# Reworked start-up of the trunk: meta-token and frame transposes, gain slot, first normalisation and the copy of h

A Trainium2 kernel in raw Bass, reviewed for correctness before it was run.

## The reference

~~~python
import jax, jax.numpy as jnp
from jax import lax
import numpy as np
D_MODEL = 1024
BATCH = 1
SEQ = 512
DEPTH = 2
CHUNK = 64
N_META = 16
D_FF = 4 * D_MODEL
EPS = 1e-5
CONV_DIM = D_MODEL // 2
CONV_WIDTH = 31
POOL_DIM = D_MODEL // 2
POOL_WINDOWS = (2, 4, 8, 16)
POOL_GROUP = POOL_DIM // len(POOL_WINDOWS)
EVEN_IN = 2 * CONV_DIM + POOL_DIM
EVEN_MIX = CONV_DIM + POOL_DIM
GLA_HEADS = 4
GLA_DK = D_MODEL // 2
GLA_DV = D_MODEL
GLA_HK = GLA_DK // GLA_HEADS
GLA_HV = GLA_DV // GLA_HEADS
GLA_GATE_RANK = 16
GLA_GATE_NORM = 16.0
ODD_IN = 2 * GLA_DK + 2 * GLA_DV + GLA_GATE_RANK
N_EVEN = (DEPTH + 1) // 2
N_ODD = DEPTH // 2
kernel_name = "hybrid_conv_pool_gla_trunk"
def rms_norm(x, g):
    xf = x.astype(jnp.float32)
    y = xf * lax.rsqrt(jnp.mean(xf * xf, axis=-1, keepdims=True) + EPS)
    return (y * g.astype(jnp.float32)).astype(x.dtype)
def layer_norm(x, g, b):
    xf = x.astype(jnp.float32)
    mu = jnp.mean(xf, axis=-1, keepdims=True)
    xc = xf - mu
    y = xc * lax.rsqrt(jnp.mean(xc * xc, axis=-1, keepdims=True) + EPS)
    return (y * g.astype(jnp.float32) + b.astype(jnp.float32)).astype(x.dtype)
def causal_depthwise_conv(u, w, b):
    c = u.shape[-1]
    lhs = jnp.pad(u, ((0, 0), (CONV_WIDTH - 1, 0), (0, 0)))
    out = lax.conv_general_dilated(
        lhs, w[:, None, :].astype(u.dtype), window_strides=(1,), padding="VALID",
        dimension_numbers=("NWC", "WIO", "NWC"), feature_group_count=c)
    return out + b.astype(u.dtype)
def trailing_mean_minus_self(u, window):
    L = u.shape[1]
    uf = u.astype(jnp.float32)
    csum = jnp.cumsum(uf, axis=1)
    cpad = jnp.pad(csum, ((0, 0), (1, 0), (0, 0)))
    lower = jnp.pad(cpad[:, :L - window + 1], ((0, 0), (window - 1, 0), (0, 0)))
    count = jnp.minimum(jnp.arange(L) + 1, window).astype(jnp.float32)[None, :, None]
    return ((csum - lower) / count - uf).astype(u.dtype)
def conv_pool_mixer(h, w_in, conv_w, conv_b, ln_g, ln_b, pool_w, pool_scale, w_out):
    bsz, L, _ = h.shape
    z = h @ w_in
    a_in, p_in = z[..., :2 * CONV_DIM], z[..., 2 * CONV_DIM:]
    a = a_in[..., :CONV_DIM] * jax.nn.sigmoid(a_in[..., CONV_DIM:])
    a = causal_depthwise_conv(a, conv_w, conv_b)
    a = jax.nn.silu(layer_norm(a, ln_g, ln_b))
    groups = [trailing_mean_minus_self(p_in[..., i * POOL_GROUP:(i + 1) * POOL_GROUP], w)
              for i, w in enumerate(POOL_WINDOWS)]
    p = jnp.stack(groups, axis=2)
    p = jnp.einsum("blgc,gcd->blgd", p, pool_w).reshape(bsz, L, POOL_DIM) * pool_scale
    return jnp.concatenate([a, p], axis=-1) @ w_out
def gla_mixer(h, w_in, gate_w2, gate_b, head_g, w_out):
    bsz, L, _ = h.shape
    z = h @ w_in
    split_at = np.cumsum([GLA_DK, GLA_DK, GLA_DV, GLA_DV]).tolist()
    q, k, v, g, r = jnp.split(z, split_at, axis=-1)
    log_a = jax.nn.log_sigmoid((r @ gate_w2 + gate_b).astype(jnp.float32)) / GLA_GATE_NORM
    pad = (-L) % CHUNK
    n_chunks = (L + pad) // CHUNK
    def to_chunks(t, hd):
        t = jnp.pad(t.astype(jnp.float32), ((0, 0), (pad, 0), (0, 0)))
        return t.reshape(bsz, n_chunks, CHUNK, GLA_HEADS, hd).transpose(1, 0, 3, 2, 4)
    qc = to_chunks(q * (GLA_HK ** -0.5), GLA_HK)
    kc = to_chunks(k, GLA_HK)
    vc = to_chunks(v, GLA_HV)
    lac = to_chunks(log_a, GLA_HK)
    cum = jnp.cumsum(lac, axis=3)
    total = cum[:, :, :, -1]
    k_dec = kc * jnp.exp(total[:, :, :, None, :] - cum)
    def step(state, inp):
        q_i, k_i, v_i, tot_i = inp
        state = jnp.exp(tot_i)[..., None] * state + jnp.einsum("bhck,bhcv->bhkv", k_i, v_i)
        o_i = jnp.einsum("bhck,bhkv->bhcv", q_i, state)
        return state, o_i
    s0 = jnp.zeros((bsz, GLA_HEADS, GLA_HK, GLA_HV), jnp.float32)
    _, o = lax.scan(step, s0, (qc, k_dec, vc, total))
    o = o.transpose(1, 0, 3, 2, 4).reshape(bsz, n_chunks * CHUNK, GLA_HEADS, GLA_HV)[:, pad:]
    o = rms_norm(o, head_g).reshape(bsz, L, GLA_DV)
    o = o * jax.nn.silu(g.astype(jnp.float32))
    return o.astype(h.dtype) @ w_out
def squared_relu_mlp(u, w1, w2):
    a = jax.nn.relu(u @ w1)
    return (a * a) @ w2
def setup_inputs(seed: int = 0) -> dict:
    key = jax.random.key(seed)
    ks = jax.random.split(key, 21)
    f32 = jnp.float32
    nrm = lambda k, shape, scale: jax.random.normal(k, shape, f32) * scale
    return {
        "x": nrm(ks[0], (BATCH, SEQ, D_MODEL), 1.0),
        "meta_tokens": nrm(ks[1], (N_META, D_MODEL), 1.0),
        "mix_norm_g": 1.0 + nrm(ks[2], (DEPTH, D_MODEL), 0.02),
        "ffn_norm_g": 1.0 + nrm(ks[3], (DEPTH, D_MODEL), 0.02),
        "ffn_w1": nrm(ks[4], (DEPTH, D_MODEL, D_FF), D_MODEL ** -0.5),
        "ffn_w2": nrm(ks[5], (DEPTH, D_FF, D_MODEL), D_FF ** -0.5),
        "cp_w_in": nrm(ks[6], (N_EVEN, D_MODEL, EVEN_IN), D_MODEL ** -0.5),
        "cp_conv_w": nrm(ks[7], (N_EVEN, CONV_WIDTH, CONV_DIM), CONV_WIDTH ** -0.5),
        "cp_conv_b": nrm(ks[8], (N_EVEN, CONV_DIM), 0.02),
        "cp_ln_g": 1.0 + nrm(ks[9], (N_EVEN, CONV_DIM), 0.02),
        "cp_ln_b": nrm(ks[10], (N_EVEN, CONV_DIM), 0.02),
        "cp_pool_w": nrm(ks[11], (N_EVEN, len(POOL_WINDOWS), POOL_GROUP, POOL_GROUP), POOL_GROUP ** -0.5),
        "cp_pool_scale": 1.0 + nrm(ks[12], (N_EVEN, POOL_DIM), 0.02),
        "cp_w_out": nrm(ks[13], (N_EVEN, EVEN_MIX, D_MODEL), EVEN_MIX ** -0.5),
        "gla_w_in": nrm(ks[14], (N_ODD, D_MODEL, ODD_IN), D_MODEL ** -0.5),
        "gla_gate_w2": nrm(ks[15], (N_ODD, GLA_GATE_RANK, GLA_DK), GLA_GATE_RANK ** -0.5),
        "gla_gate_b": nrm(ks[16], (N_ODD, GLA_DK), 0.02),
        "gla_head_g": 1.0 + nrm(ks[17], (N_ODD, GLA_HV), 0.02),
        "gla_w_out": nrm(ks[18], (N_ODD, GLA_DV, D_MODEL), GLA_DV ** -0.5),
        "final_norm_g": 1.0 + nrm(ks[19], (D_MODEL,), 0.02),
    }
def reference(x, meta_tokens, mix_norm_g, ffn_norm_g, ffn_w1, ffn_w2, cp_w_in, cp_conv_w,
              cp_conv_b, cp_ln_g, cp_ln_b, cp_pool_w, cp_pool_scale, cp_w_out, gla_w_in,
              gla_gate_w2, gla_gate_b, gla_head_g, gla_w_out, final_norm_g):
    bsz = x.shape[0]
    meta = jnp.broadcast_to(meta_tokens[None].astype(x.dtype), (bsz, N_META, D_MODEL))
    h = jnp.concatenate([meta, x], axis=1)
    for i in range(DEPTH):
        j = i // 2
        u = rms_norm(h, mix_norm_g[i])
        if i % 2 == 0:
            h = h + conv_pool_mixer(u, cp_w_in[j], cp_conv_w[j], cp_conv_b[j], cp_ln_g[j],
                                    cp_ln_b[j], cp_pool_w[j], cp_pool_scale[j], cp_w_out[j])
        else:
            h = h + gla_mixer(u, gla_w_in[j], gla_gate_w2[j], gla_gate_b[j], gla_head_g[j],
                              gla_w_out[j])
        u = rms_norm(h, ffn_norm_g[i])
        h = h + squared_relu_mlp(u, ffn_w1[i], ffn_w2[i])
    return rms_norm(h[:, N_META:], final_norm_g)
_drawn_inputs = setup_inputs
def setup_inputs(seed=0):
    import zlib
    import numpy as np
    out = dict(_drawn_inputs(seed))
    spreads = {}
    factors = {'cp_conv_b': 3.287,
     'cp_ln_g': 5.285,
     'cp_ln_b': 5.55,
     'cp_pool_scale': 4.45,
     'gla_gate_b': 8.0,
     'gla_head_g': 31.512,
     'final_norm_g': 8.083,
     'ffn_norm_g': 4.63}
    for name, (base, spread) in spreads.items():
        noise = np.random.default_rng([zlib.crc32(name.encode()), seed]).standard_normal(out[name].shape)
        drawn = base * np.exp(spread * noise) if base else spread * noise
        out[name] = __import__('jax').numpy.asarray(drawn.astype(out[name].dtype))
    for name, factor in factors.items():
        out[name] = (out[name] * factor).astype(out[name].dtype)
    return out
~~~

## The kernel before

This version passed the check below.

Parts that the change does not touch are left out, as marked.

~~~python
from contextlib import ExitStack
import concourse.bass as bass
from concourse import mybir
F32 = mybir.dt.float32
F32R = mybir.dt.float32r
ALU = mybir.AluOpType
ACT = mybir.ActivationFunctionType
P = 128
EPS = 1e-5
META = 16
SEQ = 512
TOK = META + SEQ
D = 1024
KD = D // P
FF = 4 * D
FBLK = FF // D
CONV = 512
CT = CONV // P
TAPS = 31
PG = 4
WMAX = 16
HEADS = 4
DK = 512
HK = DK // HEADS
DV = 1024
HV = DV // HEADS
RANK = 16
LOW = 2 * META
STACK = 2 * LOW
GATE_NORM = 16.0
CHUNK = 64
NCH = SEQ // CHUNK + 1
TT = SEQ // P
NS = 4
BANK = 512
SPLIT = TOK // 2
C0 = BANK - SPLIT
FLIP0 = BANK - META - 2 * P
PE_TAPS = [(2, t) for t in range(12)] + [(3, t) for t in range(31)]
DIAGS = 8
MIX_BEFORE = 10
OUT_MEAN, OUT_VAR = 3, 5
CONV_STEP, POOL_STEP, PD_STEP, MIX_STEP, OUT_STEP = 20, 2, 2, (2, 2, 1, 0), 4
V_MIX, V_FFN, V_FIN = 0, 2 * KD, 4 * KD
V_CB = V_FIN + KD
V_LG, V_LB, V_PS, V_GB = V_CB + CT, V_CB + 2 * CT, V_CB + 3 * CT, V_CB + 4 * CT
V_HG = V_GB + DK // P
NV = V_HG + HV // P
B_GLU, B_POOL = 0, CT
B_OUTP = B_POOL + 2
B_OUTC = B_OUTP + 2
B_F0 = B_OUTC + 2
B_V = B_F0 + 8 * FBLK
B_K, B_Q, B_G = B_V + 4, B_V + 6, B_V + 8
B_OUT1 = B_G + 4
B_F1 = B_OUT1 + 4
NB = B_F1 + 8 * FBLK
PAIRS = [KD // 2] * (FBLK - 1) + [KD // 2 - 1]
PARTS = [4] * (FBLK - 1) + [5]
HALF = TOK // 2
E1, T1, T2, O1, O2, T3, T4, E2 = range(8)
U_A11, U_A12, U_S1, U_S2, U_S3, U_S4, U_A22 = range(7)
UNIT = KD // 2 * P
def pair_block(b):
    first = B_F1 if b >= B_F1 else B_F0
    fb, r = divmod(b - first, 8)
    return 0 <= fb < FBLK and 4 <= r < 4 + PAIRS[fb]
GROUPS = [0]
for _b in range(NB):
    GROUPS.append(GROUPS[-1] + (4 if pair_block(_b) else 2))
FB_GROUPS = GROUPS[B_F0 + 8] - GROUPS[B_F0]
def group(n):
    return GROUPS[n // 2] + n % 2
def plan_slots():
    order = [("gain",), ("xm",)] + [("x", i) for i in range(KD // 2)]
    for c in range(CT):
        order += [("glu", 2 * c)] + [("vec",)] * (c == 0)
        order += [("glu", 2 * c + 1), ("h", 2 * c), ("h", 2 * c + 1)]
    order += [("conv", 2)] + [("p", g) for g in range(PG)]
    order += [("mix", 0), ("mix", 1), ("conv", 3), ("mix", 2), ("mix", 3)]
    order += [("outp", k) for k in range(OUT_MEAN)] + [("mean",)]
    order += [("outp", k) for k in range(OUT_MEAN, OUT_VAR)] + [("var",)]
    order += [("outp", k) for k in range(OUT_VAR, KD)] + [("outc", k) for k in range(KD)]
    slot = {}
    def add(names):
        for n in names:
            slot[n] = len(slot)
    def ffn(layer, norm):
        for fb in range(FBLK):
            last = layer == 1 and fb == FBLK - 1
# ... lines 91 to 116 left out
SLOT = plan_slots()
# ... lines 118 to 145 left out
def build_trunk(nc, x, meta_tokens, mix_norm_g, ffn_norm_g, ffn_w1, ffn_w2, cp_w_in, cp_conv_w,
                cp_conv_b, cp_ln_g, cp_ln_b, cp_pool_w, cp_pool_scale, cp_w_out, gla_w_in,
                gla_gate_w2, gla_gate_b, gla_head_g, gla_w_out, final_norm_g, out):
    with ExitStack() as ctx:
        def sb(name, shape, dt=F32, stack=ctx):
            return stack.enter_context(nc.sbuf_tensor(name, shape, dt))
        def sem(name):
            return ctx.enter_context(nc.semaphore(name))
        ps = ctx.enter_context(nc.psum_tensor("ps", [P, NS, 2 * BANK], F32))
# ... lines 155 to 237 left out
        logd = o[:, :, :].rearrange("p k t -> p (k t)")[:, 0:HEADS * TOK].rearrange(
            "p (h t) -> p h t", h=HEADS)
        o_sq = relu[:, :, :].rearrange("p a t -> p (a t)")[:, 0:KD * P].rearrange(
            "p (m h t) -> p m h t", m=HV // P, h=HEADS)
        r_raw, r_normed = act2[0:STACK, 0, :], relu[0:STACK, 0, :]
        work = [relu[:, 0, :], relu[:, 1, :], act2[:, 0, :], act2[:, 1, :]]
        conv_sum, centred_sq_sum = h_sq[:, 0, :], h_sq[:, 1, :]
        x_normed = h[:, :, :].rearrange("p k t -> p (k t)")[:, 0:TT * D].rearrange(
            "p (j d) -> p j d", d=D)
        meta_normed = relu[0:META, :, :].rearrange("p a t -> p (a t)")[:, 0:D]
        squares = conv[:, :, :].rearrange("p c t -> p (c t)")[:, 0:D]
        u_meta = sq_sum[:, 0:KD * META].rearrange("p (k t) -> p k t", t=META)
        head_diag = act2[:, 0, 0:SEQ].rearrange("p (h t) -> p h t", h=HEADS)
        x_loaded = [sem(f"x_loaded{i}") for i in range(TT)]
        x_squared = sem("x_squared")
        x_std = sem("x_std")
        x_normed_ready = sem("x_normed_ready")
        u_meta_lo_ready = sem("u_meta_lo_ready")
        u_meta_hi_ready = sem("u_meta_hi_ready")
        first_loaded = sem("first_loaded")
        gain_loaded = sem("gain_loaded")
        meta_loaded = sem("meta_loaded")
        vec_loaded = sem("vec_loaded")
        small_loaded = sem("small_loaded")
        raw_loaded = [sem(f"raw_loaded{i}") for i in range(2)]
        consts = sem("consts")
        filled_n = sem("filled")
        evac = [sem(f"evac{i}") for i in range(NS)]
# ... lines 266 to 325 left out
        N_CONST = 14
        def filled(eng, n):
            eng.wait_ge(filled_n, n + 1)
        def evacuated(eng, n):
            eng.wait_ge(evac[n % NS], n // NS + 1)
        GATE_PARTS = [(0, 2, 0, P), (2, 4, 0, P), (0, 4, P, 2 * P), (4, 6, 0, 2 * P), (0, 6, 2 * P, 3 * P),
                      (6, 7, 0, 3 * P), (0, 4, 3 * P, SEQ), (4, 7, 3 * P, SEQ), (7, 8, 0, SEQ)]
        GATE_AT = {2: (0,), 4: (1, 2), 6: (3, 4), 7: (5, 6, 7)}
# ... lines 334 to 339 left out
        FULL = (0, TOK)
        FRAMES = (META, TOK)
        HALVES = [(META + SEQ // 2 * i, META + SEQ // 2 * (i + 1)) for i in range(2)]
        def pcols(tokens):
            return (C0, C0 + TOK) if tokens == FULL else (0, tokens[1] - tokens[0])
        def slot_ap(n, tokens=FULL, rows=P):
            a, b = pcols(tokens)
            return ps[0:rows, n % NS, a:b]
# ... lines 348 to 419 left out
        def pair_hi(layer, fb, p, g):
# ... lines 421 to 427 left out
            src, hi, _ = pair_group(layer, fb, p, g)
            act.activation(hi, src, ACT.Copy).then_inc(w_hi_ready, 1)
        def pair_lo(layer, fb, p, g):
            dve = nc.vector
            pair_group_freed(dve, layer, fb, p - 1, g)
            dve.wait_ge(w_hi_ready, GROUPS[pair_raw(layer, fb, p)] + g + 1)
            src, hi, lo = pair_group(layer, fb, p, g)
            dve.tensor_tensor(lo, src, hi.bitcast(F32), ALU.subtract).then_inc(w_lo_ready, 1)
        def pair_sums(layer, fb, p):
            dve = nc.vector
# ... lines 438 to 458 left out
        def _(sp):
            x_v = x[0].rearrange("(j p) d -> p j d", p=P)
            def load_x(j):
                sp.dma_start(xin[:, j, :], x_v[:, j, :]).then_inc(x_loaded[j], 16)
            def reusable(b):
                if b >= 2:
                    sp.wait_ge(w_lo_ready, GROUPS[b - 1])
            def load(b, src):
                reusable(b)
                sp.dma_start(raw[:, b % 2, :].rearrange("p (k n) -> p k n", n=src.shape[2]), src)\
# ... lines 469 to 533 left out
        def _(pool):
# ... lines 535 to 541 left out
            pool.memset(ones_1[:, :], 1.0).then_inc(consts, 1)
            pool.memset(eps[:, :], EPS).then_inc(consts, 1)
            pool.memset(conv_in[:, :, 0:TAPS - 1], 0.0).then_inc(consts, 1)
            pool.memset(win[:, :, 0:WMAX], 0.0).then_inc(consts, 1)
# ... lines 546 to 551 left out
        def _(act):
            def prep(norm, k, n, tokens):
# ... lines 554 to 560 left out
                if t >= 2:
                    act.wait_ge(sq_sum_ready, t - 1)
                act.activation(h_sq[:, k % 2, a:b], h[:, k, a:b], ACT.Square).then_inc(h_sq_ready, 1)
            def stat(norm, tokens):
                n = SLOT["stat", norm]
                filled(act, n)
                act.activation(std[:, tokens[0]:tokens[1]], slot_ap(n, tokens), ACT.Sqrt,
                               bias=eps[:, :]).then_inc(evac[n % NS], 1)
            def tstat():
                n = SLOT["tstat", 2]
                filled(act, n)
                act.activation(std_tok[:, 0:TT], ps[:, n % NS, 0:TT], ACT.Sqrt, bias=eps[:, :])\
                   .then_inc(evac[n % NS], 1)
            act.dma_start(xmeta[:, :], meta_tokens).then_inc(meta_loaded, 16)
            act.dma_start(gain_rows[:, :], mix_norm_g.rearrange("l (k p) -> (l k) p", p=P))\
               .then_inc(gain_loaded, 16)
            act.wait_ge(consts, N_CONST)
            act.activation(std_head[:, 0:1], eps[:, :], ACT.Sqrt)
            act.wait_ge(meta_loaded, 16)
            act.activation(meta_normed, xmeta[:, :], ACT.Square, accum_out=ms_tok[0:META, TT:TT + 1])\
               .then_inc(x_squared, 1)
            act.wait_ge(x_squared, 1)
            act.activation(std_tok[0:META, TT:TT + 1], ms_tok[0:META, TT:TT + 1], ACT.Sqrt,
                           bias=eps[0:META, :], scale=1.0 / D).then_inc(x_std, 1)
            for j in range(TT):
                act.wait_ge(x_loaded[j], 16)
                act.activation(squares, xin[:, j, :], ACT.Square, accum_out=ms_tok[:, j:j + 1])\
                   .then_inc(x_squared, 1)
                act.wait_ge(x_squared, j + 2)
                act.activation(std_tok[:, j:j + 1], ms_tok[:, j:j + 1], ACT.Sqrt, bias=eps[:, :],
                               scale=1.0 / D).then_inc(x_std, 1)
                if j == 0:
                    n = SLOT["gain",]
                    filled(act, n)
                    act.activation(vec[:, 0:2 * KD], ps[:, n % NS, 0:2 * KD], ACT.Copy)\
                       .then_inc(evac[n % NS], 1)
                if j == 1:
                    evacuated(act, SLOT["xm",])
                    act.activation(u_hi[:, :, 0:META], u_meta, ACT.Copy).then_inc(u_meta_hi_ready, 1)
            evacuated(act, SLOT["gain",])
            def x_bank(k):
                return ps[:, SLOT["x", k // 2] % NS, BANK * (k % 2):BANK * (k % 2) + SEQ]
            split_hi(0)
            for k in range(KD):
                filled(act, SLOT["x", k // 2])
                act.activation(u_hi[:, k, META:], x_bank(k), ACT.Copy, scale=vec[:, V_MIX + k:V_MIX + k + 1])\
                   .then_inc(u_hi_ready, 1)
            split_hi(1)
            n = SLOT["vec",]
            filled(act, n)
            act.activation(vec[:, 2 * KD:], ps[:, n % NS, 0:NV - 2 * KD], ACT.Copy)
            act.activation(cw[:, :], ps[:, n % NS, BANK:BANK + TAPS * CT], ACT.Copy)\
               .then_inc(evac[n % NS], 1)
            split_hi(2)
            evacuated(act, n)
            act.activation(cw_hi[:, :], cw[:, :], ACT.Copy).then_inc(small_hi, 1)
            act.wait_ge(small_loaded, 96)
            act.activation(pw_hi[:, :, :], pw[:, :, :], ACT.Copy).then_inc(small_hi, 1)
            act.activation(rw_both[:, :, 0:RANK], rw[:, :].rearrange("p (k r) -> p k r", r=RANK), ACT.Copy)\
               .then_inc(small_hi, 1)
            split_hi(3)
            act.activation(gw2[:, :], gw2_raw[:, :], ACT.Copy).then_inc(small_hi, 1)
            built = [0]
            def build_diags(count):
                for i in range(built[0], min(built[0] + count, len(PE_TAPS))):
                    c, t = PE_TAPS[i]
                    col = t * CT + c
                    if i >= DIAGS:
                        diag_free(act, i - DIAGS)
                    act.activation(diag_hi[:, i % DIAGS, :], ident[:, :], ACT.Copy,
                                   scale=cw_hi[:, col:col + 1].bitcast(F32))
                    act.activation(diag_lo[:, i % DIAGS, :], ident[:, :], ACT.Copy,
                                   scale=cw_lo[:, col:col + 1]).then_inc(diag_ready, 1)
                    built[0] = i + 1
            def copy_h(k):
                n = SLOT["h", k]
                filled(act, n)
                act.activation(h[:, k, :], ps[:, n % NS, FLIP0:FLIP0 + TOK], ACT.Copy).then_inc(evac[n % NS], 1)
            act.wait_ge(small_hi, 1)
            act.wait_ge(small_lo, 1)
            for c in range(CT):
                n = SLOT["glu", 2 * c]
                filled(act, n)
                if c >= 2:
                    evacuated(act, SLOT["glu", 2 * (c - 2) + 1])
                act.activation(act2[:, c % 2, :], slot_ap(n), ACT.Sigmoid).then_inc(evac[n % NS], 1)
                split_hi(4 * c // 2 + 4)
                build_diags(2)
                split_hi(4 * c // 2 + 5)
                copy_h(2 * c)
                copy_h(2 * c + 1)
                if c >= 2:
                    evacuated(act, SLOT["glu", 2 * c + 1])
                    act.activation(ci_hi[:, c - 2, :], conv_in[:, c, :], ACT.Copy).then_inc(ci_hi_ready, 1)
            def evac_conv(c):
                n = SLOT["conv", c]
                filled(act, n)
                act.activation(conv[:, c, :], slot_ap(n), ACT.Identity,
                               bias=vec[:, V_CB + c:V_CB + c + 1]).then_inc(evac[n % NS], 1)
            build_diags(sum(c == 2 for c, _ in PE_TAPS) - built[0])
            evac_conv(2)
            for g in range(PG):
                n = SLOT["p", g]
# ... lines 664 to 671 left out
            def mix_hi(g):
                n = SLOT["mix", g]
                filled(act, n)
                act.activation(a_hi[:, PG + g, :], slot_ap(n), ACT.Copy,
                               scale=vec[:, V_PS + g:V_PS + g + 1]).then_inc(mix_hi_ready, 1)
            build_diags(len(PE_TAPS) - MIX_BEFORE + 4 - built[0])
            for g in range(2):
# ... lines 679 to 686 left out
            for c in range(CT):
                if c < CT - 1:
                    act.wait_ge(centred, c + 1)
                else:
                    evacuated(act, SLOT["mean",])
                act.activation(work[c], conv[:, c, :], ACT.Square).then_inc(ln_sq_ready, 1)
            for k in range(OUT_MEAN, OUT_VAR):
                if k % 2:
                    split_hi(2 * B_OUTC + k // 2)
            n = SLOT["var",]
            filled(act, n)
            act.activation(std[:, :], slot_ap(n), ACT.Sqrt, bias=eps[:, :]).then_inc(evac[n % NS], 1)
            for c in range(CT):
                act.wait_ge(normed, c + 1)
                act.activation(work[c], conv[:, c, :], ACT.Silu, bias=vec[:, V_LB + c:V_LB + c + 1],
                               scale=vec[:, V_LG + c:V_LG + c + 1]).then_inc(silu_ready, 1)
                if c == 0:
                    act.wait_ge(silu_ready, 1)
# ... lines 705 to 712 left out
            def paired_ffn(layer, fb, tokens):
# ... lines 714 to 721 left out
                for i in range(KD):
# ... lines 723 to 737 left out
                    if i % 2 == 0:
                        act.wait_ge(part_lo_ready, part_count(layer, fb, j))
                        act.activation(now[:, E1::E2 - E1, :], src, ACT.Square).then_inc(sq_ready, 1)
                        part_hi(E1, T1, 1)
                        if PARTS[fb] == 5:
                            part_hi(E2, E2, 1)
                    else:
                        act.activation(now[:, O1:O2 + 1, :], src, ACT.Square).then_inc(sq_ready, 1)
                        part_hi(T2, T2, 2)
                        if i == KD - 1:
# ... lines 748 to 794 left out
            def result(k, n, tokens, t):
                a, b = tokens
                evacuated(act, n)
                act.wait_ge(sq_sum_ready, t - 1)
                act.activation(h_sq[:, k % 2, a:b], h[:, k, a:b], ACT.Square).then_inc(h_sq_ready, 1)
                if k >= 2:
                    filled(act, SLOT["y", (k - 2) // 2])
                act.activation(relu[:, k % 2, a:b], h[:, k, a:b], ACT.Copy,
                               scale=vec[:, V_FIN + k:V_FIN + k + 1]).then_inc(hg_ready, 1)
            def ffn_all(layer, tokens):
                for fb in range(FBLK):
                    paired_ffn(layer, fb, tokens)
            ffn_all(0, FULL)
            def evac_v(b, t):
# ... lines 809 to 811 left out
                if t < TT:
                    act.activation(v_tok[:, t, cols], ps[:, n % NS, 0:256], ACT.Copy,
                                   scale=rstd_tok[:, t:t + 1]).then_inc(evac[n % NS], 1)
                else:
                    act.activation(v_meta[:, cols], ps[0:STACK, n % NS, 0:256], ACT.Copy)\
# ... lines 817 to 820 left out
            def gate_abs(hd):
                n = SLOT["gate", hd]
                filled(act, n)
                act.activation(decay[:, hd, :], slot_ap(n), ACT.Abs,
                               bias=vec[:, V_GB + hd:V_GB + hd + 1]).then_inc(abs_ready, 1)
            def split_v(b):
                for j in range(2):
# ... lines 828 to 853 left out
            act.wait_ge(abs_ready, HEADS)
            act.activation(decay[:, :, :], decay[:, :, :], ACT.Exp, scale=-1.0).then_inc(gexp_ready, 1)
            act.wait_ge(gexp_ready, 1)
            act.activation(decay[:, :, :], decay[:, :, :], ACT.Ln, bias=1.0).then_inc(softplus_ready, 1)
            evac_block(1)
            split_v(1)
# ... lines 860 to 889 left out
            def square_o(j):
# ... lines 891 to 894 left out
                act.activation(o_sq, o[:, :, P * j:P * (j + 1)].rearrange("p (h m) t -> p m h t", m=HV // P),
                               ACT.Square).then_inc(o_sq_ready, 1)
            def head_std(j):
                n = SLOT["hn", j]
# ... lines 899 to 940 left out
            def scale_result(i):
# ... lines 942 to 946 left out
                act.activation(y_tok[:, 2 * i, :], y_tok[:, 2 * i, :], ACT.Copy,
                               scale=rstd_tok[:, 2 * i:2 * i + 1]).then_inc(act_out, 1)
            t = 3 * KD + KD - 2
            result(KD - 2, SLOT["end", 0, KD - 2], HALVES[0], t)
# ... lines 951 to 958 left out
        def _(dve):
            V = nc.vector
            steps = [0]
            def step(ins):
                ins.then_inc(dve_step, 1)
                steps[0] += 1
                dve.wait_ge(dve_step, steps[0])
# ... lines 966 to 972 left out
            def add_squares(norm, k, tokens, extra=0):
# ... lines 974 to 976 left out
                if k == 0:
                    V.tensor_copy(sq_sum[:, a:b], h_sq[:, 0, a:b]).then_inc(sq_sum_ready, 1)
                else:
                    dve.wait_ge(sq_sum_ready, t - 1)
# ... lines 981 to 987 left out
            def recip(n, tokens):
# ... lines 989 to 992 left out
                dve.wait_ge(rstd_ready, uses[0])
            def scale_out(dst, n, tokens):
                filled(dve, n)
                V.tensor_tensor(dst, slot_ap(n, tokens), rstd[:, tokens[0]:tokens[1]], ALU.mult)\
                 .then_inc(evac[n % NS], 1)
            def add_to_h(k, n, tokens):
                a, b = tokens
                filled(dve, n)
                V.tensor_tensor(h[:, k, a:b], h[:, k, a:b], slot_ap(n, tokens), ALU.add)\
                 .then_inc(evac[n % NS], 1)
            dve.wait_ge(consts, N_CONST)
            V.memset(pin[:, :, 0:WMAX], 0.0).then_inc(pin_zeroed, 1)
            for i in range(TT + 1):
                rows, t = (META, TT) if i == 0 else (P, i - 1)
                dve.wait_ge(x_std, i + 1)
                V.reciprocal(rstd_tok[0:rows, t:t + 1], std_tok[0:rows, t:t + 1]).then_inc(rstd_tok_ready, 1)
                dve.wait_ge(rstd_tok_ready, i + 1)
                src, dst = (xmeta[:, :], meta_normed) if i == 0 else (xin[:, t, :], x_normed[:, t, :])
                V.tensor_scalar(dst, src, rstd_tok[0:rows, t:t + 1], None, ALU.mult).then_inc(x_normed_ready, 1)
                if i == 1:
                    n = SLOT["xm",]
                    evacuated(dve, SLOT["gain",])
                    filled(dve, n)
                    V.tensor_tensor(u_meta, ps[:, n % NS, 0:KD * META].rearrange("p (k t) -> p k t", t=META),
                                    vec[:, V_MIX:V_MIX + KD, None].to_broadcast([P, KD, META]), ALU.mult)\
                     .then_inc(evac[n % NS], 1)
            evacuated(dve, SLOT["xm",])
            dve.wait_ge(u_meta_hi_ready, 1)
            V.tensor_tensor(u_lo[:, :, 0:META], u_meta, u_hi[:, :, 0:META].bitcast(F32), ALU.subtract)\
             .then_inc(u_meta_lo_ready, 1)
            split_lo(0)
            for k in range(KD):
                n = SLOT["x", k // 2]
                dve.wait_ge(u_hi_ready, k + 1)
                ins = V.scalar_tensor_tensor(out=u_lo[:, k, META:],
                                             in0=ps[:, n % NS, BANK * (k % 2):BANK * (k % 2) + SEQ],
                                             scalar=vec[:, V_MIX + k:V_MIX + k + 1],
                                             in1=u_hi[:, k, META:].bitcast(F32), op0=ALU.mult,
                                             op1=ALU.subtract)
                if k % 2:
                    ins.then_inc(evac[n % NS], 1)
            split_lo(1)
            split_lo(2)
            evacuated(dve, SLOT["vec",])
            dve.wait_ge(small_hi, 3)
            V.tensor_tensor(cw_lo[:, :], cw[:, :], cw_hi[:, :].bitcast(F32), ALU.subtract)\
             .then_inc(small_lo, 1)
            V.tensor_tensor(pw_lo[:, :, :], pw[:, :, :], pw_hi[:, :, :].bitcast(F32), ALU.subtract)\
             .then_inc(small_lo, 1)
            V.tensor_tensor(rw_both[:, :, LOW:LOW + RANK], rw[:, :].rearrange("p (k r) -> p k r", r=RANK),
                            rw_both[:, :, 0:RANK].bitcast(F32), ALU.subtract).then_inc(small_lo, 1)
            split_lo(3)
            dve.wait_ge(small_hi, 4)
            at = 3 * LOW
            V.tensor_tensor(gw2[at:at + RANK, :], gw2_raw[at:at + RANK, :],
                            gw2[at:at + RANK, :].bitcast(F32), ALU.subtract).then_inc(small_lo, 1)
            taps = {c: [t for t in range(TAPS) if (c, t) not in PE_TAPS] for c in range(CT)}
            last_tile = [0]
            def run_taps(count, tiles):
                while count and any(taps[c] for c in tiles):
# ... lines 1053 to 1059 left out
                    if t == 0:
                        evacuated(dve, SLOT["glu", 2 * c + 1])
                        V.tensor_scalar(conv[:, c, :], src, wt, vec[:, V_CB + c:V_CB + c + 1],
                                        ALU.mult, ALU.add).then_inc(tap_done[c], 1)
                        continue
                    if done:
# ... lines 1066 to 1069 left out
                    V.scalar_tensor_tensor(out=conv[:, c, :], in0=src, scalar=wt, in1=conv[:, c, :],
                                           op0=ALU.mult, op1=ALU.add).then_inc(tap_done[c], 1)
            for c in range(CT):
                n = SLOT["glu", 2 * c + 1]
# ... lines 1074 to 1150 left out
            for c in range(CT):
                V.tensor_tensor(conv[:, c, :], conv[:, c, :], rstd[:, :], ALU.mult).then_inc(normed, 1)
            for c in range(CT):
                if c:
# ... lines 1155 to 1327 left out
            for hd in range(HEADS):
                dve.wait_ge(decay_ready, hd + 1)
                V.tensor_tensor(decay[:, hd, :], logd[:, hd, :], rstd[:, :], ALU.mult).then_inc(kscale_ready, 1)
            split_v(3)
            dve.wait_ge(kscale_ready, HEADS)
            V.tensor_tensor(dm[:, :, :], decay[:, :, 0:META],
                            rstd[:, None, 0:META].to_broadcast([P, HEADS, META]), ALU.mult).then_inc(dve_step, 1)
            steps[0] += 1
            for hd in range(HEADS):
# ... lines 1337 to 1478 left out
        def _(pe):
# ... lines 1480 to 1483 left out
            def parts(tokens):
                if tokens == FULL:
                    return ((C0, 0, SPLIT), (BANK, SPLIT, TOK))
                return ((0, *tokens),)
            def exact(n, lhs, rhs, count, tokens, before=None, middle=None, at=KD // 2, origin=0):
                start_slot(n)
                for k in range(count):
# ... lines 1491 to 1495 left out
                    for i, (l, r) in enumerate(((l_hi, r_lo), (l_hi, r_hi), (l_lo, r_hi))):
                        for c, a, b in parts(tokens):
                            last = mm(ps[:, n % NS, c:c + b - a], l, r[:, a - origin:b - origin],
                                      start=(k == 0 and i == 0), stop=(k == count - 1 and i == 2))
                last.then_inc(filled_n, 1)
            def plain(n, pairs, tokens):
                for i, (l, r) in enumerate(pairs):
                    for c, a, b in parts(tokens):
                        last = mm(ps[:, n % NS, c:c + b - a], l, r[:, a:b], start=(i == 0),
                                  stop=(i == len(pairs) - 1))
                last.then_inc(filled_n, 1)
            def whalf(w):
                hi, lo = w_view(w_hi, w), w_view(w_lo, w)
# ... lines 1509 to 1513 left out
            def u_wait(norm):
                return lambda k: pe.wait_ge(u_lo_ready, KD * (norm - 1) + k + 1)
            def project(n, w, tokens, before=None, middle=None, at=KD // 2):
                pe.wait_ge(w_lo_ready, group(w) + 1)
                exact(n, whalf(w), u, KD, tokens, before, middle=middle, at=at)
# ... lines 1519 to 1523 left out
            def tstat():
                n = SLOT["tstat", 2]
                start_slot(n)
                pe.wait_ge(sq_sum_ready, KD * 2)
                for t in range(TT):
                    last = mm(ps[:, n % NS, t:t + 1], sq_sum[:, META + P * t:META + P * (t + 1)],
                              ones_d[:, 0:1], start=True, stop=True)
                last.then_inc(filled_n, 1)
            def flip(dst, src, rows=P):
                return nc.tensor.transpose(dst, src, ident[0:rows, 0:rows])
            pe.wait_ge(consts, N_CONST)
            pe.wait_ge(gain_loaded, 16)
            n = SLOT["gain",]
            flip(ps[:, n % NS, 0:2 * KD], gain_rows[:, :], 2 * KD).then_inc(filled_n, 1)
            pe.wait_ge(x_normed_ready, 1)
            n = SLOT["xm",]
            for k in range(KD):
                last = flip(ps[:, n % NS, META * k:META * (k + 1)], meta_normed[:, P * k:P * (k + 1)], META)
            last.then_inc(filled_n, 1)
            for j in range(TT):
                pe.wait_ge(x_normed_ready, j + 2)
                for k in range(KD):
                    n = SLOT["x", k // 2]
                    if j == 0 and k % 2 == 0:
                        start_slot(n)
                    c = BANK * (k % 2) + P * j
                    last = flip(ps[:, n % NS, c:c + P], x_normed[:, j, P * k:P * (k + 1)])
                    if j == TT - 1 and k % 2:
                        last.then_inc(filled_n, 1)
            def flip_x(n, k):
                start_slot(n)
                flip(ps[:, n % NS, FLIP0:FLIP0 + META], xmeta[:, P * k:P * (k + 1)], META)
                for j in range(TT):
                    c = FLIP0 + META + P * j
                    last = flip(ps[:, n % NS, c:c + P], xin[:, j, P * k:P * (k + 1)])
                last.then_inc(filled_n, 1)
            def input_wait(k):
                if k == 0:
                    pe.wait_ge(u_meta_lo_ready, 1)
                evacuated(pe, SLOT["x", k // 2])
            for c in range(CT):
                project(SLOT["glu", 2 * c], 2 * B_GLU + 2 * c, FULL,
                        input_wait if c == 0 else None)
                if c == 0:
                    n = SLOT["vec",]
                    start_slot(n)
                    pe.wait_ge(vec_loaded, 144)
                    flip(ps[:, n % NS, 0:NV - 2 * KD], vec_rows[:, :], NV - 2 * KD)
                    flip(ps[:, n % NS, BANK:BANK + TAPS * CT], cw_rows[:, :], TAPS * CT)\
                        .then_inc(filled_n, 1)
                project(SLOT["glu", 2 * c + 1], 2 * B_GLU + 2 * c + 1, FULL)
                flip_x(SLOT["h", 2 * c], 2 * c)
                flip_x(SLOT["h", 2 * c + 1], 2 * c + 1)
            def conv_taps(c):
                n = SLOT["conv", c]
                start_slot(n)
                pe.wait_ge(ci_lo_ready, c - 1)
                mine = [i for i, (tile, _) in enumerate(PE_TAPS) if tile == c]
                for i in mine:
                    if i == len(PE_TAPS) - MIX_BEFORE:
                        mix(0)
                        mix(1)
                    t = PE_TAPS[i][1]
                    pe.wait_ge(diag_ready, i + 1)
                    d_hi, d_lo = diag_hi[:, i % DIAGS, :], diag_lo[:, i % DIAGS, :]
                    x_hi, x_lo = ci_hi[:, c - 2, t:t + TOK], ci_lo[:, c - 2, t:t + TOK]
                    for m, (l, r) in enumerate(((d_hi, x_lo), (d_hi, x_hi), (d_lo, x_hi))):
                        for col, a, b in parts(FULL):
                            last = mm(ps[:, n % NS, col:col + b - a], l, r[:, a:b],
                                      start=(i == mine[0] and m == 0), stop=(i == mine[-1] and m == 2))
                    last.then_inc(filled_n if i == mine[-1] else diag_used, 1)
            def mix(g):
                if g == 0:
                    pe.wait_ge(small_lo, 2)
                exact(SLOT["mix", g], lambda k: (pw_hi[:, g, :], pw_lo[:, g, :]),
                      lambda k: (a_hi[:, g, :], a_lo[:, g, :]), 1, FULL,
# ... lines 1600 to 1630 left out
            def paired_ffn(layer, fb, tokens):
                w = (tokens[1] - tokens[0]) // 2
                for i in range(KD):
                    half = 2 * (B_F1 if layer else B_F0) + 16 * fb + i
                    pe.wait_ge(w_lo_ready, group(half) + 1)
                    exact(SLOT["ffn", layer, fb, i], whalf(half), u, KD, tokens,
                          u_wait(2 * layer + 1) if fb == i == 0 else None)
                    if fb == 0 and i == 0:
                        stat(2 * layer + 1, tokens)
                for p in range(PAIRS[fb]):
# ... lines 1641 to 1665 left out
                    product(x_bank, U_S3, T3, False).then_inc(product_done, 1)
                    product(y, U_S4, O2, False).then_inc(filled_n, 1)
                    pe.wait_ge(w_lo_ready, groups + 4)
                    pe.wait_ge(seeded, 2 * q + 2)
                    product(low, U_A22, T4, False).then_inc(filled_n, 1)
                    if layer == 1 and fb == FBLK - 1 and p == 1:
                        flip_y(0)
# ... lines 1673 to 1676 left out
            def whole_tile(n, half, halves, w):
# ... lines 1678 to 1680 left out
                for k in range(KD):
                    l_hi, l_lo = weights(k)
                    for i, (l, c) in enumerate(((l_hi, c_lo), (l_hi, c_hi), (l_lo, c_hi))):
                        for at, parts in halves:
                            last = mm(ps[:, n % NS, at:at + w], l, c[:, parts[k % 2], k // 2, 0:w],
                                      start=(k == 0 and i == 0), stop=(k == KD - 1 and i == 2))
                last.then_inc(filled_n, 1)
            def ffn_all(layer, tokens):
                for fb in range(FBLK):
                    paired_ffn(layer, fb, tokens)
            def flip_y(i):
                n = SLOT["y", i]
                start_slot(n)
                for k in (2 * i, 2 * i + 1):
                    pe.wait_ge(hg_ready, k + 1)
                    for j in range(TT):
                        c = BANK * (k % 2) + P * j
                        last = flip(ps[:, n % NS, c:c + P], relu[:, k % 2, META + P * j:META + P * (j + 1)])
                last.then_inc(filled_n, 1)
            ffn_all(0, FULL)
            pe.wait_ge(small_lo, 3)
            def project_r(k):
                n = SLOT["r",]
# ... lines 1704 to 1708 left out
                if k == KD - 1:
                    last.then_inc(filled_n, 1)
            def v_tile(b, t, k):
                n, a = SLOT["v", b, t], META + P * t
# ... lines 1713 to 1718 left out
                if k == KD - 1:
                    last.then_inc(filled_n, 1)
            start_slot(SLOT["r",])
            for k in range(KD - 1):
# ... lines 1723 to 1731 left out
            def project_v(b, t):
# ... lines 1733 to 1740 left out
                for k in range(KD):
                    for i, w in enumerate((w_lo, w_hi)):
                        r = w[:, (B_V + b) % 2, :].rearrange("p (k n) -> p k n", k=KD)
                        last = mm(ps[0:STACK, n % NS, 0:256], um_both[:, k, :], r[:, k, :],
                                  start=(k == 0 and i == 0), stop=(k == KD - 1 and i == 1))
                last.then_inc(filled_n, 1)
            def gate(hd):
                start_slot(SLOT["gate", hd])
# ... lines 1749 to 1751 left out
            pe.wait_ge(r_parts_ready, 2)
            pe.wait_ge(small_lo, 4)
            gate(0)
            gate(1)
# ... lines 1756 to 1761 left out
            def flip_k(hd):
# ... lines 1763 to 1766 left out
                for j in range(TT):
                    flip(ps[:, n % NS, P * j:P * (j + 1)], kd[:, META + P * j:META + P * (j + 1)])
                flip(ps[0:STACK, n % NS, BANK:BANK + P], km[:, hd % 2, :]).then_inc(filled_n, 1)
            def project_k(hd):
                project(SLOT["k", hd], 2 * B_K + hd, FULL)
# ... lines 1772 to 1877 left out
_INS = ["x", "meta_tokens", "mix_norm_g", "ffn_norm_g", "ffn_w1", "ffn_w2", "cp_w_in", "cp_conv_w",
        "cp_conv_b", "cp_ln_g", "cp_ln_b", "cp_pool_w", "cp_pool_scale", "cp_w_out", "gla_w_in",
        "gla_gate_w2", "gla_gate_b", "gla_head_g", "gla_w_out", "final_norm_g"]
def kernel(**inputs):
# ... lines 1882 to 1887 left out
    for name in _INS:
        a = _np.ascontiguousarray(inputs[name])
        arrays[f"in_{name}_dram"] = a
        args.append(nc.dram_tensor(f"in_{name}_dram", a.shape, _mybir.dt.from_np(a.dtype),
                                   kind="ExternalInput").ap())
    shape = inputs["x"].shape
    args.append(nc.dram_tensor("out_dram", shape, _mybir.dt.float32, kind="ExternalOutput").ap())
# ... lines 1895 to 1898 left out
~~~

## The change

The change shortens the opening of the kernel by merging the meta-token transposes into the gain's PSUM slot and moving the meta sum of squares to the vector engine. Frame 0 is normalised before the meta rows, and the transposes of frames 0 and 1 start before the gain slot is released. The residual `h` is now filled by one two-tile copy per slot, with the meta columns parked in `sq_sum` and copied once. A new semaphore `x_lo_ready` lets the first projection go on to the even k tiles after k = 0 without waiting for the odd one of the pair.

~~~diff
--- before.py
+++ after.py
@@ -34,9 +34,8 @@
 NS = 4
 BANK = 512
 SPLIT = TOK // 2
 C0 = BANK - SPLIT
-FLIP0 = BANK - META - 2 * P
 PE_TAPS = [(2, t) for t in range(12)] + [(3, t) for t in range(31)]
 DIAGS = 8
 MIX_BEFORE = 10
 OUT_MEAN, OUT_VAR = 3, 5
@@ -71,12 +70,12 @@
 FB_GROUPS = GROUPS[B_F0 + 8] - GROUPS[B_F0]
 def group(n):
     return GROUPS[n // 2] + n % 2
 def plan_slots():
-    order = [("gain",), ("xm",)] + [("x", i) for i in range(KD // 2)]
+    order = [("gain",)] + [("x", i) for i in range(KD // 2)]
     for c in range(CT):
         order += [("glu", 2 * c)] + [("vec",)] * (c == 0)
-        order += [("glu", 2 * c + 1), ("h", 2 * c), ("h", 2 * c + 1)]
+        order += [("glu", 2 * c + 1), ("h", c)]
     order += [("conv", 2)] + [("p", g) for g in range(PG)]
     order += [("mix", 0), ("mix", 1), ("conv", 3), ("mix", 2), ("mix", 3)]
     order += [("outp", k) for k in range(OUT_MEAN)] + [("mean",)]
     order += [("outp", k) for k in range(OUT_MEAN, OUT_VAR)] + [("var",)]
@@ -246,11 +245,17 @@
             "p (j d) -> p j d", d=D)
         meta_normed = relu[0:META, :, :].rearrange("p a t -> p (a t)")[:, 0:D]
         squares = conv[:, :, :].rearrange("p c t -> p (c t)")[:, 0:D]
         u_meta = sq_sum[:, 0:KD * META].rearrange("p (k t) -> p k t", t=META)
+        meta_cols = sq_sum[:, KD * META:2 * KD * META].rearrange("p (k t) -> p k t", t=META)
         head_diag = act2[:, 0, 0:SEQ].rearrange("p (h t) -> p h t", h=HEADS)
         x_loaded = [sem(f"x_loaded{i}") for i in range(TT)]
         x_squared = sem("x_squared")
+        meta_squared = sem("meta_squared")
+        gain_turned = sem("gain_turned")
+        gain_ready = sem("gain_ready")
+        u_meta_ready = sem("u_meta_ready")
+        x_lo_ready = sem("x_lo_ready")
         x_std = sem("x_std")
         x_normed_ready = sem("x_normed_ready")
         u_meta_lo_ready = sem("u_meta_lo_ready")
         u_meta_hi_ready = sem("u_meta_hi_ready")
@@ -575,30 +580,26 @@
             act.dma_start(gain_rows[:, :], mix_norm_g.rearrange("l (k p) -> (l k) p", p=P))\
                .then_inc(gain_loaded, 16)
             act.wait_ge(consts, N_CONST)
             act.activation(std_head[:, 0:1], eps[:, :], ACT.Sqrt)
-            act.wait_ge(meta_loaded, 16)
-            act.activation(meta_normed, xmeta[:, :], ACT.Square, accum_out=ms_tok[0:META, TT:TT + 1])\
-               .then_inc(x_squared, 1)
-            act.wait_ge(x_squared, 1)
-            act.activation(std_tok[0:META, TT:TT + 1], ms_tok[0:META, TT:TT + 1], ACT.Sqrt,
-                           bias=eps[0:META, :], scale=1.0 / D).then_inc(x_std, 1)
             for j in range(TT):
                 act.wait_ge(x_loaded[j], 16)
                 act.activation(squares, xin[:, j, :], ACT.Square, accum_out=ms_tok[:, j:j + 1])\
                    .then_inc(x_squared, 1)
-                act.wait_ge(x_squared, j + 2)
+                act.wait_ge(x_squared, j + 1)
                 act.activation(std_tok[:, j:j + 1], ms_tok[:, j:j + 1], ACT.Sqrt, bias=eps[:, :],
                                scale=1.0 / D).then_inc(x_std, 1)
                 if j == 0:
-                    n = SLOT["gain",]
-                    filled(act, n)
-                    act.activation(vec[:, 0:2 * KD], ps[:, n % NS, 0:2 * KD], ACT.Copy)\
-                       .then_inc(evac[n % NS], 1)
-                if j == 1:
-                    evacuated(act, SLOT["xm",])
+                    act.wait_ge(meta_squared, 1)
+                    act.activation(std_tok[0:META, TT:TT + 1], ms_tok[0:META, TT:TT + 1], ACT.Sqrt,
+                                   bias=eps[0:META, :], scale=1.0 / D).then_inc(x_std, 1)
+                    act.wait_ge(gain_turned, 1)
+                    act.activation(vec[:, 0:2 * KD], ps[:, SLOT["gain",] % NS, 0:2 * KD], ACT.Copy)\
+                       .then_inc(gain_ready, 1)
+                if j == 2:
+                    act.wait_ge(u_meta_ready, 1)
                     act.activation(u_hi[:, :, 0:META], u_meta, ACT.Copy).then_inc(u_meta_hi_ready, 1)
-            evacuated(act, SLOT["gain",])
+            act.wait_ge(gain_ready, 1)
             def x_bank(k):
                 return ps[:, SLOT["x", k // 2] % NS, BANK * (k % 2):BANK * (k % 2) + SEQ]
             split_hi(0)
             for k in range(KD):
@@ -631,14 +632,13 @@
                                    scale=cw_hi[:, col:col + 1].bitcast(F32))
                     act.activation(diag_lo[:, i % DIAGS, :], ident[:, :], ACT.Copy,
                                    scale=cw_lo[:, col:col + 1]).then_inc(diag_ready, 1)
                     built[0] = i + 1
-            def copy_h(k):
-                n = SLOT["h", k]
+            def copy_h(c):
+                n = SLOT["h", c]
                 filled(act, n)
-                act.activation(h[:, k, :], ps[:, n % NS, FLIP0:FLIP0 + TOK], ACT.Copy).then_inc(evac[n % NS], 1)
-            act.wait_ge(small_hi, 1)
-            act.wait_ge(small_lo, 1)
+                act.activation(h[:, 2 * c:2 * c + 2, META:], ps[:, n % NS, :].rearrange("p (k t) -> p k t", k=2),
+                               ACT.Copy).then_inc(evac[n % NS], 1)
             for c in range(CT):
                 n = SLOT["glu", 2 * c]
                 filled(act, n)
                 if c >= 2:
@@ -646,10 +646,11 @@
                 act.activation(act2[:, c % 2, :], slot_ap(n), ACT.Sigmoid).then_inc(evac[n % NS], 1)
                 split_hi(4 * c // 2 + 4)
                 build_diags(2)
                 split_hi(4 * c // 2 + 5)
-                copy_h(2 * c)
-                copy_h(2 * c + 1)
+                copy_h(c)
+                if c == 0:
+                    act.activation(h[:, :, 0:META], meta_cols, ACT.Copy)
                 if c >= 2:
                     evacuated(act, SLOT["glu", 2 * c + 1])
                     act.activation(ci_hi[:, c - 2, :], conv_in[:, c, :], ACT.Copy).then_inc(ci_hi_ready, 1)
             def evac_conv(c):
@@ -1001,23 +1002,28 @@
                 V.tensor_tensor(h[:, k, a:b], h[:, k, a:b], slot_ap(n, tokens), ALU.add)\
                  .then_inc(evac[n % NS], 1)
             dve.wait_ge(consts, N_CONST)
             V.memset(pin[:, :, 0:WMAX], 0.0).then_inc(pin_zeroed, 1)
-            for i in range(TT + 1):
-                rows, t = (META, TT) if i == 0 else (P, i - 1)
+            dve.wait_ge(meta_loaded, 16)
+            V.scalar_tensor_tensor(out=meta_normed, in0=xmeta[:, :], scalar=1.0, in1=xmeta[:, :], op0=ALU.mult,
+                                   op1=ALU.mult, accum_out=ms_tok[0:META, TT:TT + 1]).then_inc(meta_squared, 1)
+            for i, t in enumerate((0, TT, 1, 2, 3)):
+                rows = META if t == TT else P
                 dve.wait_ge(x_std, i + 1)
                 V.reciprocal(rstd_tok[0:rows, t:t + 1], std_tok[0:rows, t:t + 1]).then_inc(rstd_tok_ready, 1)
                 dve.wait_ge(rstd_tok_ready, i + 1)
-                src, dst = (xmeta[:, :], meta_normed) if i == 0 else (xin[:, t, :], x_normed[:, t, :])
+                src, dst = (xmeta[:, :], meta_normed) if t == TT else (xin[:, t, :], x_normed[:, t, :])
                 V.tensor_scalar(dst, src, rstd_tok[0:rows, t:t + 1], None, ALU.mult).then_inc(x_normed_ready, 1)
-                if i == 1:
-                    n = SLOT["xm",]
-                    evacuated(dve, SLOT["gain",])
+                if t == 1:
+                    n = SLOT["gain",]
+                    dve.wait_ge(gain_ready, 1)
                     filled(dve, n)
-                    V.tensor_tensor(u_meta, ps[:, n % NS, 0:KD * META].rearrange("p (k t) -> p k t", t=META),
-                                    vec[:, V_MIX:V_MIX + KD, None].to_broadcast([P, KD, META]), ALU.mult)\
-                     .then_inc(evac[n % NS], 1)
-            evacuated(dve, SLOT["xm",])
+                    turned = ps[:, n % NS, BANK:BANK + 2 * KD * META].rearrange("p (a k t) -> p a k t", a=2, t=META)
+                    V.tensor_tensor(u_meta, turned[:, 1, :, :], vec[:, V_MIX:V_MIX + KD, None].to_broadcast([P, KD, META]),
+                                    ALU.mult).then_inc(u_meta_ready, 1)
+                    V.tensor_copy(meta_cols, turned[:, 0, :, :]).then_inc(evac[n % NS], 1)
+            evacuated(dve, SLOT["gain",])
+            dve.wait_ge(u_meta_ready, 1)
             dve.wait_ge(u_meta_hi_ready, 1)
             V.tensor_tensor(u_lo[:, :, 0:META], u_meta, u_hi[:, :, 0:META].bitcast(F32), ALU.subtract)\
              .then_inc(u_meta_lo_ready, 1)
             split_lo(0)
@@ -1028,10 +1034,9 @@
                                              in0=ps[:, n % NS, BANK * (k % 2):BANK * (k % 2) + SEQ],
                                              scalar=vec[:, V_MIX + k:V_MIX + k + 1],
                                              in1=u_hi[:, k, META:].bitcast(F32), op0=ALU.mult,
                                              op1=ALU.subtract)
-                if k % 2:
-                    ins.then_inc(evac[n % NS], 1)
+                ins.then_inc(evac[n % NS] if k % 2 else x_lo_ready, 1)
             split_lo(1)
             split_lo(2)
             evacuated(dve, SLOT["vec",])
             dve.wait_ge(small_hi, 3)
@@ -1533,35 +1538,54 @@
                 return nc.tensor.transpose(dst, src, ident[0:rows, 0:rows])
             pe.wait_ge(consts, N_CONST)
             pe.wait_ge(gain_loaded, 16)
             n = SLOT["gain",]
-            flip(ps[:, n % NS, 0:2 * KD], gain_rows[:, :], 2 * KD).then_inc(filled_n, 1)
+            flip(ps[:, n % NS, 0:2 * KD], gain_rows[:, :], 2 * KD).then_inc(gain_turned, 1)
+            def flip_meta(a, src):
+                for k in range(KD):
+                    c = BANK + META * (KD * a + k)
+                    last = flip(ps[:, n % NS, c:c + META], src[:, P * k:P * (k + 1)], META)
+                return last
+            def flip_normed(j, k):
+                m = SLOT["x", k // 2]
+                if j == 0 and k % 2 == 0:
+                    start_slot(m)
+                c = BANK * (k % 2) + P * j
+                last = flip(ps[:, m % NS, c:c + P], x_normed[:, j, P * k:P * (k + 1)])
+                if j == TT - 1 and k % 2:
+                    last.then_inc(filled_n, 1)
+            pe.wait_ge(meta_loaded, 16)
+            flip_meta(0, xmeta)
             pe.wait_ge(x_normed_ready, 1)
-            n = SLOT["xm",]
-            for k in range(KD):
-                last = flip(ps[:, n % NS, META * k:META * (k + 1)], meta_normed[:, P * k:P * (k + 1)], META)
-            last.then_inc(filled_n, 1)
-            for j in range(TT):
+            for k in range(KD - 2):
+                flip_normed(0, k)
+            pe.wait_ge(x_normed_ready, 2)
+            flip_meta(1, meta_normed).then_inc(filled_n, 1)
+            pe.wait_ge(x_normed_ready, 3)
+            for k in range(KD - 2):
+                flip_normed(1, k)
+            for j in range(2):
+                for k in (KD - 2, KD - 1):
+                    flip_normed(j, k)
+            for j in range(2, TT):
                 pe.wait_ge(x_normed_ready, j + 2)
                 for k in range(KD):
-                    n = SLOT["x", k // 2]
-                    if j == 0 and k % 2 == 0:
-                        start_slot(n)
-                    c = BANK * (k % 2) + P * j
-                    last = flip(ps[:, n % NS, c:c + P], x_normed[:, j, P * k:P * (k + 1)])
-                    if j == TT - 1 and k % 2:
-                        last.then_inc(filled_n, 1)
-            def flip_x(n, k):
+                    flip_normed(j, k)
+            def flip_x(c):
+                n = SLOT["h", c]
                 start_slot(n)
-                flip(ps[:, n % NS, FLIP0:FLIP0 + META], xmeta[:, P * k:P * (k + 1)], META)
-                for j in range(TT):
-                    c = FLIP0 + META + P * j
-                    last = flip(ps[:, n % NS, c:c + P], xin[:, j, P * k:P * (k + 1)])
+                for i in range(2):
+                    for j in range(TT):
+                        at, k = BANK * i + P * j, 2 * c + i
+                        last = flip(ps[:, n % NS, at:at + P], xin[:, j, P * k:P * (k + 1)])
                 last.then_inc(filled_n, 1)
             def input_wait(k):
                 if k == 0:
                     pe.wait_ge(u_meta_lo_ready, 1)
-                evacuated(pe, SLOT["x", k // 2])
+                if k % 2:
+                    evacuated(pe, SLOT["x", k // 2])
+                else:
+                    pe.wait_ge(x_lo_ready, k // 2 + 1)
             for c in range(CT):
                 project(SLOT["glu", 2 * c], 2 * B_GLU + 2 * c, FULL,
                         input_wait if c == 0 else None)
                 if c == 0:
@@ -1571,10 +1595,9 @@
                     flip(ps[:, n % NS, 0:NV - 2 * KD], vec_rows[:, :], NV - 2 * KD)
                     flip(ps[:, n % NS, BANK:BANK + TAPS * CT], cw_rows[:, :], TAPS * CT)\
                         .then_inc(filled_n, 1)
                 project(SLOT["glu", 2 * c + 1], 2 * B_GLU + 2 * c + 1, FULL)
-                flip_x(SLOT["h", 2 * c], 2 * c)
-                flip_x(SLOT["h", 2 * c + 1], 2 * c + 1)
+                flip_x(c)
             def conv_taps(c):
                 n = SLOT["conv", c]
                 start_slot(n)
                 pe.wait_ge(ci_lo_ready, c - 1)
~~~

## The check

The check is the build for the chip, then a run in the instruction-level simulator with its race detector on. The run must end, and the outputs must be finite and agree with the reference within bounds. The ways it can end:

A. it passes
B. a data race: two accesses to the same memory (SBUF, PSUM or DRAM) that nothing orders, a PSUM bank conflict among them
C. a semaphore race: a wait that different increments can meet, or an increment or clear that is not ordered with a wait and can change what the wait sees
D. deadlock or hang: instructions wait on each other for ever, whether the build finds the cycle, the simulator stops, or the run times out
E. NaN or inf turns up in an output or on the way
F. wrong values: finite, but they differ from the reference by more than the check allows
G. a read of memory that was never written or still holds another tile's data, or an access out of bounds
H. the build refuses the kernel: no space, an operand or instruction that the hardware rules do not allow, or a check of the builder such as low-precision accumulation
I. the chip stops the program with an error

## The review, before the run

**Gain slot (slot 0).**
- PE writes the gain to columns 0:16 (first bank), then both meta transposes to 512:768 (second bank).
- ACT reads the first bank after `gain_turned`. DVE reads the second after `filled(dve, n)`.
- The only `evac[0]` increment is on the `meta_cols` copy. DVE passed `gain_ready` before it, so ACT's read is covered too.
- `start_slot` for `("x", 3)`, now slot 4, waits for that increment. Safe.

**Counts.**
- `x_std` rises as frame 0, meta, frames 1, 2, 3, which matches `enumerate((0, TT, 1, 2, 3))`.
- `x_normed_ready` is 1 for frame 0, 2 for meta and 3 to 5 for frames 1 to 3. PE's waits of 1, 2, 3 and `j + 2` fit.
- `x_squared` now ends at 4, and its waits are `j + 1`.
- `filled_n` rises in slot order: gain, x0 to x3, glu 0, vec, glu 1, h 0.
- `x_lo_ready` rises on even k, and PE waits for `k // 2 + 1`.

**Deadlock.** PE reaches `start_slot(4)` after `x_normed_ready` 3. DVE then needs only `gain_ready` and `filled_n` 1, and both come earlier. ACT gives `x_std` 4 before it waits for `u_meta_ready`. There is no cycle.

**Meta data.**
- `meta_normed` is written twice by DVE, ordered through `meta_squared`, ACT and `x_std` 2.
- `turned[:, 0]` and `turned[:, 1]` match `BANK + META * (KD * a + k)`.
- ACT's read of `meta_cols` follows `filled` of slot 8, which follows DVE's evacuation of slot 4.
- `x_normed` aliases `h`, but its last transpose precedes `("h", 0)`.
- The two-bank copy is [128, 2, 512] on both sides.

**Numerics.** `accum_out` on `scalar_tensor_tensor` must sum although `op1` is `mult`. No visible line confirms that, so some risk stays.

**Least trusted: the conv-tap weights on ACT.** The change deletes `act.wait_ge(small_hi, 1)` and `act.wait_ge(small_lo, 1)` before the `for c in range(CT)` loop and puts nothing in their place. The first `build_diags(2)`, at c = 0, reads `scale=cw_hi[:, col:col + 1]` and `scale=cw_lo[:, col:col + 1]`. `build_diags` waits only through `diag_free`, and only for `i >= DIAGS`.

- DVE writes `cw_lo` after `split_lo(2)`, `evacuated(dve, SLOT["vec",])` and `small_hi` 3. For i = 0 and 1, ACT needs a wait that only a later DVE event can meet.
- `filled(act, SLOT["glu", 0])` is slot 5 and needs `filled_n` 6. ACT already waited for 7 at vec, so it adds nothing. PE's glu 0 needs only `w_lo_ready` 1 and the u parts.
- `split_hi(4)` needs raw block 2. `reusable(2)` waits for `w_lo_ready >= GROUPS[1]` = 2, which is `split_lo(1)`, before the `cw_lo` write. Reuse of weight half 0 needs only glu 0.
- Block 3 needs `w_lo_ready` 4, which would cover `cw_lo`, but that is `split_hi(6)` at c = 1, too late.
- The sigmoid has no evacuation wait for c < 2.

So the cross-engine read of `cw_lo` is unordered. `cw_hi` is also read by its own writer with no completion wait. The Trainium skill's page "VectorE: DVE Perf Modes" reports stale reads when a ScalarE accumulator output becomes the next operation's `scale` with no semaphore between. The code elsewhere waits for this case, as in `evacuated(act, n)` before `cw_hi` reads `cw`.

By time DVE probably wins. After `small_hi` 3 ACT still runs `split_hi(3)`, `gw2`, a sigmoid and `split_hi(4)`, while `cw_lo` is 124 columns. NaN or unwritten reads are therefore less likely than a report from the race detector. Only a wait inside the hidden body of `split_hi` could close the hole, and buffer reuse gives it no reason to wait that far.

Chances: A 17, B 69, C 2, D 2, E 1, F 3, G 3, H 3, I 0.

Forecast: B

## The result

The version failed with a data race.

~~~text
RaceCondition: Single-core race (core 0)
READ(cw_hi) without proper synchronization with prior op WRITE(cw_hi) which is Activation instruction #28, but this READ is only synchronized with Activation instructions through #26.
Prior Instruction I-349 : ACT Activation wait:S[evac2]>=2 out=[dt.float32r@cw_hi_set:[[124, 128], [1, 124]]] in=[dt.float32@cw_set:[[124, 128], [1, 124]], 0, 1, 0] func=ActivationFunctionType.Copy  update:S[small_hi]++1
Current Instruction I-361 : ACT Activation out=[dt.float32r@diag_hi_set:[[1024, 128], [1, 128]]] in=[dt.float32@ident_set:[[128, 128], [1, 128]], 0, dt.float32@cw_hi_set+2:[[124, 128], [1, 1]], 0] func=ActivationFunctionType.Copy 
~~~

## The repair

A later version passed the same check. Against the failing version:

~~~diff
--- before.py
+++ after.py
@@ -632,18 +632,20 @@
                                    scale=cw_hi[:, col:col + 1].bitcast(F32))
                     act.activation(diag_lo[:, i % DIAGS, :], ident[:, :], ACT.Copy,
                                    scale=cw_lo[:, col:col + 1]).then_inc(diag_ready, 1)
                     built[0] = i + 1
             def copy_h(c):
                 n = SLOT["h", c]
                 filled(act, n)
                 act.activation(h[:, 2 * c:2 * c + 2, META:], ps[:, n % NS, :].rearrange("p (k t) -> p k t", k=2),
                                ACT.Copy).then_inc(evac[n % NS], 1)
+            act.wait_ge(small_hi, 1)
+            act.wait_ge(small_lo, 1)
             for c in range(CT):
                 n = SLOT["glu", 2 * c]
                 filled(act, n)
                 if c >= 2:
                     evacuated(act, SLOT["glu", 2 * (c - 2) + 1])
                 act.activation(act2[:, c % 2, :], slot_ap(n), ACT.Sigmoid).then_inc(evac[n % NS], 1)
                 split_hi(4 * c // 2 + 4)
                 build_diags(2)
                 split_hi(4 * c // 2 + 5)
~~~

## Why

**The fault.** The change deletes two lines that stood before ACT's `for c in range(CT)` loop and puts nothing in their place:

- `act.wait_ge(small_hi, 1)`
- `act.wait_ge(small_lo, 1)`

At c = 0 that loop calls `build_diags(2)`. For i = 0 the code takes `PE_TAPS[0]` = (2, 0), so `col = t * CT + c` = 2. The first activation reads `scale=cw_hi[:, col:col + 1].bitcast(F32)` and the second reads `scale=cw_lo[:, col:col + 1]`. Inside `build_diags` the only wait is `diag_free`, under `if i >= DIAGS`. It does not run for i = 0 or 1.

**How the message comes about.** The reported read is `cw_hi_set+2`, going into `diag_hi_set`, which is exactly i = 0. It carries no wait. The prior write is `act.activation(cw_hi[:, :], cw[:, :], ACT.Copy).then_inc(small_hi, 1)`. Its printed wait `S[evac2]>=2` fits `evacuated(act, n)` for vec: slot 6, with 6 % 4 = 2 and 6 // 4 + 1 = 2.

That wait proves that the `cw` copy has finished, because the copy raises `evac[2]`. Next come `split_hi(2)` and then the `cw_hi` write. If the copy is #26 and `split_hi(2)` is one activation, the write is #28, as the tool says. Counting the visible ACT instructions from the top gives the same numbers if the two `act.dma_start` calls count and each `split_hi` is one activation.

Nothing between the write and the read waits for an event that depends on an ACT instruction after #26:

- `filled` of glu 0 needs `filled_n` 6, and ACT had already waited for 7 at vec.
- The message confirms that the `small_loaded` wait and the hidden `split_hi` bodies add nothing later.

Both accesses are on ACT. For these two instructions the detector does not take program order on ACT as completion.

**The second hazard.** The next activation in `build_diags` reads `cw_lo`, which DVE writes only after `dve.wait_ge(small_hi, 3)`. By the visible code, ACT has no wait for that write before this read either. The tool stopped at the first report, so the run does not show this one.

**The repair.** It restores the same two lines just before the loop.

- `small_hi` is first raised by the `cw_hi` copy, so a value of 1 means that copy has completed. This answers the reported race.
- `small_lo` is first raised by the `cw_lo` subtraction, so a value of 1 orders the second read.

Both are waits on the producers' completion, so this is a cure and not a silencing. There is no cycle: DVE needs vec evacuated and `small_hi` 3, and ACT issues all of that earlier.

The repair changes nothing else. The merged gain slot, the moved sum of squares with `accum_out`, `x_lo_ready`, the new order of transposes and the two-bank copy of `h` stay as they were. They have no part in the fault, and they passed in the later version.

**Not settled.** No run restores one wait alone. By the code, `small_lo` 1 implies `small_hi` 3, so the `small_lo` wait might order both reads (not run). Restoring only `small_hi` would answer the printed message and leave `cw_lo` open (not run).

## On a chip

For `cw_hi` harm is unlikely though not excluded: the code runs several ACT instructions between write and read, and the Trainium skill's page "VectorE: DVE Perf Modes" measured stale same-engine reads only for consecutive instructions, with one intervening operation enough to remove them on the vector engine. The unordered `cw_lo` read is a real cross-engine hazard: if DVE ran late, the first diagonals would be built from old bytes and the conv values would be wrong. This rests on that page and the code; no chip run is shown.

## The review in hindsight

The review was right in letter and in place. The deciding step was to list the deleted waits and ask what replaces them: "The change deletes `act.wait_ge(small_hi, 1)` and `act.wait_ge(small_lo, 1)` before the `for c in range(CT)` loop and puts nothing in their place." It then tried remaining waits with numbers: `filled` of slot 5, reuse of raw blocks 2 and 3, and `diag_free` from i = 8 on. None reached the writes of `cw_hi` or `cw_lo` before the first reads; block 3 would cover `cw_lo`, but only at c = 1.

One matter of weight: it put the cross-engine `cw_lo` read first and came to `cw_hi` second, with "`cw_hi` is also read by its own writer with no completion wait" and the support for it. The tool reported `cw_hi`, which `build_diags` reads one instruction earlier. The comparison the review drew, with `evacuated(act, n)` standing before `cw_hi` reads `cw`, was already a sign that this kernel puts a wait between a write and a read on ACT itself.

The doubt about `accum_out` with `op1` as `mult` did not come true: those lines are unchanged in the version that passed.

## What to carry to other kernels

When a diff deletes a semaphore wait, list every buffer whose producer or reader that semaphore counts, find the first later read or overwrite of each that needs that order, and look for another wait or an explicit drain, before that access, that covers the counted instruction. Program order on ACT or DVE does not stand in for that wait: the race detector here rejected an ACT read of an ACT write, and the skill measured stale same-engine reads on silicon. After a first report, check the neighbouring operand too, since the tool here named only one.
